# A change to a kernel

A Trainium2 kernel in Tile. Each change is traced through the code before it is run; then its result is given, and at the end why.

## The inputs

From the reference program:

~~~python
D_MODEL = 1024
BATCH = 1
SEQ = 128
DEPTH = 2
DEC_BATCH = 1
DEC_SEQ = 1024
PAST_LEN = 256
F32 = jnp.float32
GRID_W = 64
N_HEADS = 8
N_KV = 2
HEAD_DIM = 64
Q_GROUP = N_HEADS // N_KV
ATT_WIDTH = N_HEADS * HEAD_DIM
KV_WIDTH = N_KV * HEAD_DIM
ROPE_AXIS_DIM = HEAD_DIM // 2
ROPE_THETA = 10000.0
Q_BLOCK = 128
SC_WIDTH = D_MODEL - ATT_WIDTH
CONV_WIDTH = 3
C_HEADS = 8
C_DK = D_MODEL // C_HEADS
C_DV = D_MODEL // C_HEADS
C_WIDTH = C_HEADS * C_DK
CHUNK = 32
D_FF = 2816
N_ATTN_LAYERS = (DEPTH + 1) // 2
N_REC_LAYERS = DEPTH // 2
EVEN_IN_WIDTH = ATT_WIDTH + 2 * KV_WIDTH + 3 * SC_WIDTH
EVEN_SPLITS = (ATT_WIDTH, ATT_WIDTH + KV_WIDTH, ATT_WIDTH + 2 * KV_WIDTH,
               ATT_WIDTH + 2 * KV_WIDTH + SC_WIDTH, ATT_WIDTH + 2 * KV_WIDTH + 2 * SC_WIDTH)
ALPHA = (2 * DEPTH) ** 0.25
BETA = (8 * DEPTH) ** -0.25
EPS = 1e-6
kernel_name = 'hybrid_diffusion_prefix_trunk_step'
_drawn_inputs = setup_inputs
def setup_inputs(seed: int = 0) -> dict:
    key = jax.random.key(seed)
    ks = jax.random.split(key, 25)
    def nrm(idx, shape, scale):
        return jax.random.normal(ks[idx], shape, F32) * scale
    d_in = D_MODEL ** -0.5
    return {
        'x_prompt': nrm(0, (BATCH, SEQ, D_MODEL), 1.0),
        'x_sample': nrm(1, (DEC_BATCH, DEC_SEQ, D_MODEL), 1.0),
        'cache_k': nrm(2, (DEC_BATCH, N_ATTN_LAYERS, PAST_LEN, N_KV, HEAD_DIM), 1.0),
        'cache_v': nrm(3, (DEC_BATCH, N_ATTN_LAYERS, PAST_LEN, N_KV, HEAD_DIM), 1.0),
        'state_hgrn': nrm(4, (DEC_BATCH, N_REC_LAYERS, 2, C_HEADS, C_DK, C_DV), 0.5),
        'c': nrm(5, (DEC_BATCH, D_MODEL), 1.0),
        'c_ctx': nrm(6, (D_MODEL,), 1.0),
        'w_mod': nrm(7, (DEPTH, D_MODEL, 6 * D_MODEL), 0.5 * d_in),
        'b_mod': nrm(8, (DEPTH, 6 * D_MODEL), 0.02),
        'ln1_g': 1.0 + nrm(9, (DEPTH, D_MODEL), 0.02),
        'ln1_b': nrm(10, (DEPTH, D_MODEL), 0.02),
        'ln2_g': 1.0 + nrm(11, (DEPTH, D_MODEL), 0.02),
        'ln2_b': nrm(12, (DEPTH, D_MODEL), 0.02),
        'attn_w_in': nrm(13, (N_ATTN_LAYERS, D_MODEL, EVEN_IN_WIDTH), d_in),
        'attn_q_gain': 1.0 + nrm(14, (N_ATTN_LAYERS, HEAD_DIM), 0.02),
        'attn_k_gain': 1.0 + nrm(15, (N_ATTN_LAYERS, HEAD_DIM), 0.02),
        'sconv_w': nrm(16, (N_ATTN_LAYERS, CONV_WIDTH, SC_WIDTH), CONV_WIDTH ** -0.5),
        'attn_w_out': nrm(17, (N_ATTN_LAYERS, ATT_WIDTH + SC_WIDTH, D_MODEL), (ATT_WIDTH + SC_WIDTH) ** -0.5 * BETA),
        'hgrn_w_in': nrm(18, (N_REC_LAYERS, D_MODEL, 5 * C_WIDTH), d_in),
        'hgrn_lb_logits': nrm(19, (DEPTH, 2, C_WIDTH), 0.5),
        'hgrn_norm_g': 1.0 + nrm(20, (N_REC_LAYERS, C_DV), 0.02),
        'hgrn_w_out': nrm(21, (N_REC_LAYERS, C_WIDTH, D_MODEL), C_WIDTH ** -0.5 * BETA),
        'ffn_w_up': nrm(22, (DEPTH, D_MODEL, 2 * D_FF), d_in),
        'ffn_conv_w': nrm(23, (DEPTH, CONV_WIDTH, 2 * D_FF), CONV_WIDTH ** -0.5),
        'ffn_w_down': nrm(24, (DEPTH, D_FF, D_MODEL), D_FF ** -0.5 * BETA),
    }
def setup_inputs(seed=0):
    import zlib
    import numpy as np
    out = dict(_drawn_inputs(seed))
    spreads = {}
    factors = {'cache_k': 8.0,
     'cache_v': 8.0,
     'state_hgrn': 8.0,
     'attn_q_gain': 8.0,
     'attn_k_gain': 9.023,
     'hgrn_norm_g': 48.764}
    for name, (base, spread) in spreads.items():
        noise = np.random.default_rng([zlib.crc32(name.encode()), seed]).standard_normal(out[name].shape)
        drawn = base * np.exp(spread * noise) if base else spread * noise
        out[name] = jnp.asarray(drawn.astype(out[name].dtype))
    for name, factor in factors.items():
        out[name] = (out[name] * factor).astype(out[name].dtype)
    return out
~~~

## The kernel

This version passes the check below. Parts that the changes do not touch are left out, as marked.

~~~python
from contextlib import ExitStack
import numpy as np
import concourse.bass as bass
import concourse.tile as tile
from concourse import mybir
from concourse.masks import make_identity
F32 = mybir.dt.float32
F32R = mybir.dt.float32r
U8 = mybir.dt.uint8
I32 = mybir.dt.int32
AF = mybir.ActivationFunctionType
ALU = mybir.AluOpType
ET = mybir.EngineType
ALL = {ET.PE, ET.Activation, ET.Pool, ET.DVE, ET.SP}
AX = mybir.AxisListType
PSUM = bass.MemoryType.PSUM
P = 128
D = 1024
KT = 8
NT = 9
NTOK = 1152
FF = 2816
NF = 22
DEPTH = 2
ALPHA = float((2 * DEPTH) ** 0.25)
EPS = 1e-6
GRID_W = 64
HD = 64
PW = 1160
# ... lines 30 to 35 stand in the diff
    [(1, 768, 770, 384)],
]
FGROUPS = [[0, 1], [2, 3, 4, 5], [6, 7, 8, 9], [10, 11, 12, 13], [14, 15, 16, 17], [18, 19, 20, 21]]
def r32(ap):
    return ap.bitcast(F32)
def oidx(t):
    return 0 if t == 0 else 129 + 128 * (t - 1)
def hsegs(c, padded):
    return [(cond, h0 if padded else y0, n) for cond, y0, h0, n in GSEG[c]]
FILL = {"arrays": 2, "level": 4, "state": 2, "out": 4}
EARLY = 3
class Halves:
    def __init__(self, halves):
        self.halves = halves
    def ks(self, k, kk, c0, n):
        return self.halves[k // 4][:, k % 4:k % 4 + kk, c0:c0 + n]
    def k(self, k, c0, n):
        return self.halves[k // 4][:, k % 4, c0:c0 + n]
def build(tc, ins, outs, consts):
    nc = tc.nc
    ctx = ExitStack()
    mm = nc.tensor.matmul
    cst = ctx.enter_context(tc.tile_pool(name="cst", reuse_waits="tile", bufs=1))
    wp = ctx.enter_context(tc.tile_pool(name="wp", reuse_waits="tile", bufs=1))
    hp = ctx.enter_context(tc.tile_pool(name="hp", reuse_waits="tile", bufs=1))
    dp = ctx.enter_context(tc.tile_pool(name="dp", bufs=1, space=bass.MemoryType.DRAM))
    def mm3(ps, l, r, start, stop):
        mm(ps, l[0], r[0], start=start, stop=False)
        mm(ps, l[0], r[1], start=False, stop=False)
        mm(ps, l[1], r[0], start=False, stop=stop)
    def wraw(src, a, b, ring=None):
        pool, bufs = ring or (wp, 2)
        raw = pool.tile([P, 1024], F32, tag="wraw", bufs=bufs, name="wraw")
        nc.sync.dma_start(raw[:, :a * b].rearrange("p (a b) -> p a b", b=b), src)
        return raw, a, b
    def wsplit(raw, a, b, ring=None, eng=None):
        n = a * b
        pool, bufs = ring or (wp, 3)
        hi = pool.tile([P, 1024], F32R, tag="whi", bufs=bufs, name="whi")
        lo = pool.tile([P, 1024], F32R, tag="wlo", bufs=bufs, name="wlo")
        nc.scalar.activation(hi[:, :n], raw[:, :n], AF.Copy)
        (eng or nc.gpsimd).tensor_tensor(lo[:, :n], raw[:, :n], r32(hi[:, :n]), op=ALU.subtract)
        return (hi[:, :n].rearrange("p (a b) -> p a b", b=b),
                lo[:, :n].rearrange("p (a b) -> p a b", b=b))
    def wload(src, a, b, ring=None, eng=None):
        return wsplit(*wraw(src, a, b), ring, eng)
    def wcols(w, c0, n=P):
        return w[:, c0:c0 + n].rearrange("(k p) f -> p k f", p=P)
# ... lines 84 to 95 left out
    fcw = cst.tile([P, 264], F32, name="fcw")
    sil = cst.tile([P, 2, KT], F32, name="sil")
    mods = cst.tile([P, 2, 2, 48], F32, name="mods")
    s1 = cst.tile([P, 2, KT], F32, name="s1")
    hgb = cst.tile([P, 2, 2, 2, 2, KT], F32, name="hgb")
    lbc = cst.tile([P, 2, 16], F32, name="lbc")
    gd = [[dp.tile([2, D], F32, name=f"gd{l}{a}") for a in range(2)] for l in range(2)]
    def mod_col(l, cond, j, k):
        return mods[:, l, cond, j * KT + k:j * KT + k + 1]
    def mod_chunk(l, f0, psp, tag):
# ... lines 106 to 109 left out
        pending.append(finish)
    def mod_pieces(l, f0, psp, tag):
        wm = ins["w_mod"][l].rearrange("(k p) f -> p k f", p=P)
        raws = {}
        def load(a):
            raws[a] = accp.tile([P, 1024], F32, tag="mraw", bufs=2, name="mraw")
            nc.sync.dma_start(raws[a].rearrange("p (a b) -> p a b", b=512), wm[:, 2 * a:2 * a + 2, f0:f0 + 512])
        def compute(a):
            if a == 0:
                raws["acc"] = accp.tile([P, 2, 512], F32, tag="macc", bufs=mbufs, name="macc")
            acc, raw = raws["acc"], raws.pop(a)
# ... lines 121 to 128 left out
        def finish():
            c0 = f0 // P
# ... lines 131 to 140 left out
    def mod_finish(keep=0):
        while len(pending) > keep:
            pending.pop(0)()
    def gate_store(l, j):
        for cond in range(2):
            nc.sync.dma_start(gd[l][j // 3][cond].rearrange("(k p) -> p k", p=P), mods[:, l, cond, j * KT:(j + 1) * KT])
# ... lines 147 to 149 left out
    def new_h(padded=True):
        hT = tuple(Halves([hp.tile([P, 4, PW], F32R, tag=f"h{q}{a}", name=f"h{q}{a}") for a in range(2)])
# ... lines 152 to 167 left out
    def ln_stats(z, small, two=False):
        st = small.tile([P, 2, 6], F32, tag="bst", bufs=3, name="bst")
        mv = small.tile([P, 4], F32, tag="bmv", bufs=3, name="bmv")
        for hf in range(2):
# ... lines 172 to 183 left out
        nc.vector.scalar_tensor_tensor(z, p2, 1.0, z if other is None else other, op0=ALU.mult, op1=ALU.add,
                                       accum_out=mv[:, 0:1])
        nc.vector.tensor_scalar(mv[:, 1:2], mv[:, 0:1], -1.0 / D, None, op0=ALU.mult)
        nc.scalar.activation(p2 if junk is None else junk, z, AF.Square, bias=mv[:, 1:2], accum_out=mv[:, 2:3])
# ... lines 188 to 193 left out
    def affine_rows(pool, l, i):
        gb = pool.tile([P, 2, D], F32, tag="gb", name="gb")
        for a, name in enumerate(("ln2_g", "ln2_b") if i else ("ln1_g", "ln1_b")):
            nc.sync.dma_start(gb[:, a, :], ins[name][l].partition_broadcast(P))
        return gb
# ... lines 199 to 201 left out
    def ln_affine(xn, gb, out, dst, eng=None):
# ... lines 203 to 206 left out
    def ln_out(c, xns, l, i, bank, tmp, hT, segs, ks=range(0, KT, 2)):
        for k0 in ks:
            t2 = tmp()[:, :768].rearrange("p (a b) -> p a b", b=384)
# ... lines 210 to 224 left out
            for cond, h0, n in segs:
                hi = hT[0].ks(k0, 2, h0, n)
                lo = hT[1].ks(k0, 2, h0, n)
# ... lines 228 to 231 left out
    pu = qk.enter_context(tc.tile_pool(name="puA", reuse_waits="tile", bufs=1, space=PSUM))
    w_in = ins["attn_w_in"][0]
    hT = new_h()
    def bank(name):
        return pd.tile([P, 512], F32, tag="d", name=name)
    with ExitStack() as st:
        pd = st.enter_context(tc.tile_pool(name="pdS", reuse_waits="tile", bufs=5, space=PSUM))
        sp = st.enter_context(tc.tile_pool(name="sp", reuse_waits="tile", bufs=1))
# ... lines 240 to 249 left out
        ps = bank("psA")
# ... lines 251 to 259 left out
        def load_x(q):
            cols = slice(q * 256, (q + 1) * 256)
            xq.append(sp.tile([P, NT, 256], F32, tag="xq", bufs=3, name="xq"))
# ... lines 263 to 266 left out
        def modulation(b):
            parts = []
            for a in range(2):
                raw = sp.tile([P, 4, 2, P], F32, tag="mr", bufs=6, name="mr")
                for j in range(2):
                    nc.sync.dma_start(raw[:, :, j, :], wm[:, 4 * a:4 * a + 4, j, b * P:(b + 1) * P])
                hi = sp.tile([P, 4, 256], F32R, tag="mhi", bufs=4, name="mhi")
# ... lines 274 to 295 left out
            ht = sp.tile([P, NTOK], F32, tag="ht", bufs=2, name="ht")
# ... lines 297 to 327 left out
        ps = bank("psB")
        nc.tensor.transpose(ps[:, 0:P], rB, ident)
        nc.vector.tensor_copy(colB, ps[:, 0:P])
        ps = bank("psC")
# ... lines 332 to 349 left out
    av = ap.enter_context(tc.tile_pool(name="av", reuse_waits="tile", bufs=1))
# ... lines 351 to 358 left out
        ps = pu.tile([P, 3, 512], F32, tag="u", name="psu")
# ... lines 360 to 365 left out
    with ExitStack() as st:
        wk = st.enter_context(tc.tile_pool(name="wk", reuse_waits="tile", bufs=1))
        st.enter_context(qk)
        pus = [st.enter_context(tc.tile_pool(name="puA2", reuse_waits="tile", bufs=1, space=PSUM)), pu]
        pd = st.enter_context(tc.tile_pool(name="pdA", reuse_waits="tile", bufs=2, space=PSUM))
        def work(shape, tag, bufs=2):
# ... lines 372 to 381 left out
        for a, src in enumerate(("cache_k", "cache_v")):
# ... lines 383 to 472 left out
    sp_ = ap.enter_context(tc.tile_pool(name="scp", reuse_waits="tile", bufs=1))
    sc32 = sp_.tile([P, 4, SW], F32, name="sc32")
    with ExitStack() as st:
        wk = st.enter_context(tc.tile_pool(name="wkc", reuse_waits="tile", bufs=1))
        accp, mbufs = wk, 2
        pu = st.enter_context(tc.tile_pool(name="puC0", reuse_waits="tile", bufs=2, space=PSUM))
        pd = st.enter_context(tc.tile_pool(name="pdC0", reuse_waits="tile", bufs=2, space=PSUM))
# ... lines 480 to 487 left out
            pr = wk.tile([P, 3, IW], F32, tag="pr", bufs=1, name="pr")
# ... lines 489 to 503 left out
    with ExitStack() as st:
        at = st.enter_context(tc.tile_pool(name="at", reuse_waits="tile", bufs=1))
        pB = st.enter_context(tc.tile_pool(name="pB", reuse_waits="tile", bufs=8, space=PSUM))
        def bank(name):
            return pB.tile([P, 512], F32, tag="b", name=name)
# ... lines 509 to 515 left out
        steps = pieces
# ... lines 517 to 522 left out
            qs = wp.tile([P, 1024], F32, tag="wraw", bufs=2, name="qs").rearrange(
                "p (h a d) -> p h a d", a=2, d=HD)
# ... lines 525 to 607 left out
            PT = wp.tile([P, 1024], F32R, tag=("wlo", "whi")[turn["kt"] % 2], bufs=3, name="PT").rearrange(
                "p (a b) -> p a b", b=512)
            PTs[i] = PT
            if i % 5 == 5 - 1:
                p32 = wp.tile([P, 1024], F32, tag="wraw", bufs=2, name="p32")[:, :512]
# ... lines 613 to 693 left out
        for a, b in ((768, SW), (384, 768), (0, 384)):
            for j in range(4):
                hi = rhsb[0][:, j, a:b]
# ... lines 697 to 701 left out
    xd = [dp.tile([NTOK, D], F32, name=f"xd{n}") for n in range(2)]
    sd = [dp.tile([NF, P, SW], F32, name=f"sd{n}") for n in range(2)]
    xh = [dp.tile([NTOK, D], F32, name=f"xh{n}") for n in range(2)]
    ogd = dp.tile([8, P, NTOK], F32, name="ogd")
    ypool = {}
    def open_y(n):
        ypool["st"] = ExitStack()
        ypool["p"] = ypool["st"].enter_context(tc.tile_pool(name=f"yp{n}", reuse_waits="tile", bufs=1, side="right"))
    def new_y():
        return [ypool["p"].tile([P, D], F32, tag=f"y{t}", name=f"y{t}") for t in range(NT)]
    def cond_of(t):
        return 0 if t == 0 else 1
    def rows_of(x, t):
        return x[t * P:(t + 1) * P, :]
    def out_projection():
        wk = prj.enter_context(tc.tile_pool(name="wk3", reuse_waits="tile", bufs=1))
        pt_ = prj.enter_context(tc.tile_pool(name="ptB", reuse_waits="tile", bufs=2, space=PSUM))
        pd = prj.enter_context(tc.tile_pool(name="pdB", reuse_waits="tile", bufs=3, space=PSUM))
        ln_scales(0, 0)
        hT = rhsA
        w_out = ins["attn_w_out"][0]
        def w_unit(n):
            hf, kk = n // 4, n % 4
# ... lines 725 to 736 left out
        def tmp():
            return wk.tile([P, 768], F32, tag="ht", bufs=2, name="ht")
# ... lines 739 to 743 left out
        todo, pss = [], {}
        def products(t, hf):
            o = oidx(t)
            if hf == 0:
                pss[t] = pd.tile([P, 2, 512], F32, tag="d", name="psd")
            for k in range(KT):
                w = units[4 * hf + k // 2]
                mm3(pss[t][:, hf, :], (rhsA[0].k(k, o, P), rhsA[1].k(k, o, P)),
                    (w[0][:, k % 2, :], w[1][:, k % 2, :]), k == 0, k == KT - 1)
# ... lines 753 to 777 left out
    wpre = []
    def up_cols(l, n):
        return wcols(ins["ffn_w_up"][l], (n // 2 if n % 2 else NF + n // 2) * P), KT, P
    def ffn_raws(l):
        wpre.extend(wraw(*up_cols(l, n)) for n in range(2))
    def ffn_splits(l, n, eng=None):
        for _ in range(n):
            wpre.append(wsplit(*wpre.pop(0), eng=eng))
    def down_unit(l, u):
        w_dn = ins["ffn_w_down"][l].rearrange("(f p) d -> p f d", p=P)
        f0, hf = (0, u) if u < 2 else (2 + 4 * ((u - 2) // 4) + 2 * (u % 2), (u - 2) // 2 % 2)
        return w_dn[:, f0:f0 + 2, hf * 512:(hf + 1) * 512], 2, 512
    def ffn_up(l, hT, mod_list, xdst, steps, y, dw):
        with ExitStack() as st:
            fp = st.enter_context(tc.tile_pool(name=f"fp{l}", reuse_waits="tile", bufs=1))
            nonlocal accp, mbufs
            accp, mbufs = fp, 2
            pd = st.enter_context(tc.tile_pool(name=f"pdF{l}", reuse_waits="tile", bufs=2, space=PSUM))
            pu = st.enter_context(tc.tile_pool(name=f"puF{l}", reuse_waits="tile", bufs=2, space=PSUM))
            N = 2 * NF
            ws = {0: wpre.pop(0), 1: wpre.pop(0)}
            raws = {2: wraw(*up_cols(l, 2))}
            pss, cvs, pieces = {}, {}, []
            def bank():
                return pd.tile([P, 512], F32, tag="d", name="psl")
            def tmp():
                return fp.tile([P, 768], F32, tag="ht", bufs=2, name="ht")
            def products(n, order):
                if n not in pss:
                    pss[n] = pu.tile([P, 3, 512], F32, tag="u", name="psu")
                w, ps = ws[n], pss[n]
                for c, k in order:
                    a = c * OW
                    mm3(ps[:, c, :IW], (w[0][:, k, :], w[1][:, k, :]),
                        (hT[0].k(k, a, IW), hT[1].k(k, a, IW)), k == 0, k == KT - 1)
            def conv(n):
                ps, f = pss.pop(n), n // 2 if n % 2 else NF + n // 2
                t = fp.tile([P, SW], F32, tag="cv", bufs=4, name="cv")
                t3 = t.rearrange("p (a b) -> p a b", b=OW)
                cw = [fcw[:, l * 132 + q * 44 + f:l * 132 + q * 44 + f + 1] for q in range(3)]
                if n == N - 1:
                    last = fp.tile([P, 3, IW], F32, tag="last", name="last")
                    nc.scalar.activation(last, ps[:, :, :IW], AF.Copy)
                    ps = last
                nc.scalar.activation(t3, ps[:, :, 1:1 + OW], AF.Copy, scale=cw[1])
                nc.vector.scalar_tensor_tensor(t3, ps[:, :, 0:OW], cw[0], t3, op0=ALU.mult, op1=ALU.add)
                nc.vector.scalar_tensor_tensor(t3, ps[:, :, 2:2 + OW], cw[2], t3, op0=ALU.mult, op1=ALU.add)
                if n % 2 == 0:
                    nc.scalar.activation(t, t, AF.Silu)
                else:
                    nc.vector.tensor_tensor(t, t, cvs[n - 1], op=ALU.mult)
                cvs[n] = t
            def order(c):
                return [(c, k) for k in range(KT)]
            def store(n):
                if n > 0 and n % 2:
                    nc.sync.dma_start(sd[l][n // 2], cvs.pop(n))
                    cvs.pop(n - 1)
            def prepare(n):
                if n + 3 < N:
                    raws[n + 3] = wraw(*up_cols(l, n + 3))
                elif n + 3 - N < 2:
                    raws[n + 3] = wraw(*down_unit(l, n + 3 - N))
                if n + 2 < N:
                    ws[n + 2] = wsplit(*raws.pop(n + 2))
            def mods_ahead():
                for a in range(2):
                    if not pieces and mod_list:
                        fs = mod_pieces(*mod_list.pop(0), pd, "d")
                        pieces.extend([(fs, b) for b in range(4)])
                    if pieces:
                        fs, b = pieces.pop(0)
                        fs[0](b)
                        ready.append((fs, b))
            ready, ends = [], []
            gb = affine_rows(fp, l, 0)
            for n in range(N):
                while ends and ends[0][0] <= n - 2:
                    ends.pop(0)[1]()
                if n == 0:
                    for c in (2, 1, 0):
                        todo = steps.get(c - 1, [])
                        for x in range(2):
                            for kh in range(2):
                                products(x, order(c)[4 * kh:4 * kh + 4])
                                if todo:
                                    todo.pop(0)(bank, tmp)
                    nc.scalar.activation(gb, gb, AF.Copy, scale=ALPHA)
                elif n > 1:
                    products(n, order(2) + order(1) + order(0) if n < N - 1 else
                             [(c, 4 * kh + k) for kh in range(2) for c in (2, 1, 0) for k in range(4)])
                ws.pop(n)
                store(n - 2)
                if n == N - 1:
                    for u in range(2):
                        dws[u] = wsplit(*raws.pop(N + u))
                if n:
                    conv(n - 1)
                prepare(n)
                for fs, b in ready:
                    fs[1](b)
                    if b == 3:
                        ends.append((n, fs[2]))
                ready.clear()
                if 2 <= n <= 18 and n % 2 == 0:
                    t = NT - n // 2
                    residual(y[t], gb, (nc.gpsimd, nc.gpsimd))
                if 4 <= n <= 20 and n % 2 == 0:
                    t = NT + 1 - n // 2
                    nc.sync.dma_start(rows_of(xdst, t), y[t])
                if n >= 1:
                    mods_ahead()
                if n == 32:
                    gate_store(l, 5)
                if n == N - 4:
                    for a in range(2):
                        sraws.append(sraw(l, a, dw))
                if n == N - 1:
                    for f in range(2):
                        split_s(l, f, dw)
                if l == 0 and n == 20:
                    gate_store(1, 2)
            conv(N - 1)
            store(N - 1)
# ... lines 902 to 910 stand in the diff
        gi = next(i for i, grp in enumerate(FGROUPS) if f in grp)
        n, a = f - FGROUPS[gi][0], gi % 2
# ... lines 913 to 922 stand in the diff
            lp = st.enter_context(tc.tile_pool(name=f"lp{l}", reuse_waits="tile", bufs=1))
            pl = st.enter_context(tc.tile_pool(name=f"plF{l}", reuse_waits="tile", bufs=2, space=PSUM))
            su = st.enter_context(ExitStack())
            pd = su.enter_context(tc.tile_pool(name=f"pdD{l}", reuse_waits="tile", bufs=6, space=PSUM))
            y = new_y()
            NU = NF
            us, raws = dws, {}
            def split_unit(u):
                us[u] = wsplit(*raws.pop(u), (lp, 3) if u in (5, 6, 7, 8, 12, 13, 14, 18, 19, 20) else None)
            def raw_unit(u):
                if u < NU:
                    raws[u] = wraw(*down_unit(l, u))
            def lbank():
                return pl.tile([P, 512], F32, tag="l", name="psl")
            def x1_tile():
                return lp.tile([P, D], F32, tag="xx", bufs=2, name="x1")
            rows = lp.tile([P, 2, D], F32, name="rows")
            def products(ps, gi, t, units):
                o = oidx(t)
                s, m = parts[gi], len(FGROUPS[gi])
                for n in range(m):
                    w = us[units[n // 2]]
                    mm3(ps, (s[0].k(n, o, P), s[1].k(n, o, P)), (w[0][:, n % 2, :], w[1][:, n % 2, :]),
                        n == 0, n == m - 1)
            later, xxs, gb = [], {}, None
            def x1_pair(n):
                if n < 18:
                    xx = x1_tile()
# ... lines 951 to 960 stand in the diff
                    units = [hf] if gi == 0 else [4 * gi - 2 + 2 * hf, 4 * gi - 1 + 2 * hf]
                    nxt = [2, 3] if units == [1] else [] if gi == 0 else [units[0] + 2, units[0] + 3]
                    last = gi == len(FGROUPS) - 2
                    if last and hf:
                        nxt += [units[0] + 4]
                    for t in range(NT - 1, -1, -1):
                        ps = pd.tile([P, 512], F32, tag="d", name="psd")
                        products(ps, gi, t, units)
                        if gi == 0:
                            nc.scalar.activation(y[t][:, cols], ps, AF.Copy)
                        else:
                            nc.vector.tensor_tensor(y[t][:, cols], y[t][:, cols], ps, op=ALU.add)
                        if t in (8, 6, 3) and nxt:
                            u = nxt.pop(0)
                            split_unit(u)
                            raw_unit(u + 2)
                        if t in (7, 5, 4, 2) and nf < FGROUPS[gi + 1][-1] + 1 and (t > 3 or gi == 0):
                            if gi == 0 or nf < FGROUPS[gi + 1][0] + 2 * (hf + 1):
                                split_s(l, nf, dw)
                                nf += 1
                        if gi == 1 and t == 1 and hf == 0:
# ... lines 982 to 988 stand in the diff
                            n = 9 * hf + NT - 1 - t
                            if n % 2 == 0:
                                x1_pair(n + 2)
                            nc.gpsimd.tensor_tensor(yy, yy, rows[:, cond_of(t), cols], op=ALU.mult)
                            later.append((yy, xxs.pop(n)))
                            if len(later) > 2:
                                a, b = later.pop(0)
                                nc.vector.tensor_tensor(a, a, b, op=ALU.add)
            for a, b in later:
                nc.vector.tensor_tensor(a, a, b, op=ALU.add)
            su.close()
            pw = st.enter_context(tc.tile_pool(name=f"pwF{l}", reuse_waits="tile", bufs=3, space=PSUM))
            gi = len(FGROUPS) - 1
            todo, behind, end = [], [], None
            def settle(t):
# ... lines 1004 to 1008 left out
                behind = tail(t, y, gb, x1_tile, lbank, lp, todo)
            for t in range(NT - 1, -1, -1):
                ps = pw.tile([P, 2, 512], F32, tag="w", name="psw")
                products(ps[:, 0, :], gi, t, [NU - 4, NU - 3])
                if t == NT - 1:
# ... lines 1014 to 1016 left out
                if todo:
                    todo.pop(0)()
                products(ps[:, 1, :], gi, t, [NU - 2, NU - 1])
                if todo:
                    todo.pop(0)()
                p2 = ps.rearrange("p a b -> p (a b)")
                nc.vector.tensor_tensor(p2, p2, rows[:, cond_of(t), :], op=ALU.mult)
                end = ln_sums(y[t], p2, lp)
# ... lines 1025 to 1031 left out
    def tail0(t, y, gb, x1_tile, bank, lp, todo):
        if t == NT - 1:
            ln_scales(0, 1)
            state["h"] = tuple(Halves([hp.tile([P, 4, PW], F32R, tag=f"h{q}0", name=f"h{q}0"),
                                       parts[len(FGROUPS) - 1][q].halves[0]]) for q in range(2))
        if t % 3 == 0:
            c = t // 3
            fs = [lambda bank, tmp, k0=k0: ln_out(c, y[3 * c:3 * c + 3], 0, 1, bank, tmp, state["h"], hsegs(c, False),
                                                  (k0,)) for k0 in range(0, KT, 2)]
            def tmp():
                return lp.tile([P, 768], F32, tag="ht", bufs=2, name="ht")
            n = (0, 3, 4)[c]
            later0.extend(fs[n:])
            now = [lambda f=f: f(bank, tmp) for f in fs[:n]]
            if c:
                todo.append(lambda: None)
            now[2:2] = [lambda: None] * (c == 2)
            todo += now
        return []
    state = {}
    region = ExitStack()
    region.enter_context(tc.manual_schedule(engines=ALL))
    open_y(0)
    y = new_y()
    prj = ExitStack()
    steps = {0: out_projection()}
    prj.close()
    dwx = ExitStack()
    dw = dwx.enter_context(tc.tile_pool(name="dw", reuse_waits="tile", bufs=1))
    ffn_up(0, rhsA, mod_todo + [(1, f0) for f0 in range(512, 6144, 512)], xd[0], steps, y, dw)
    w_in = ins["hgrn_w_in"][0]
    def first_raw(n):
        w0.append(wraw(wcols(w_in, (0, 1024, 3072)[n]), KT, P))
# ... lines 1065 to 1071 left out
    hT = state["h"]
    gpx, gsx, psx = ExitStack(), ExitStack(), ExitStack()
    gp = gpx.enter_context(tc.tile_pool(name="gp", reuse_waits="tile", bufs=1))
    gs = gsx.enter_context(tc.tile_pool(name="gs", reuse_waits="tile", bufs=1))
    pm = psx.enter_context(tc.tile_pool(name="pmG", reuse_waits="tile", bufs=2, space=PSUM))
    pp = psx.enter_context(tc.tile_pool(name="ppG", reuse_waits="tile", bufs=2, space=PSUM))
    psc = psx.enter_context(tc.tile_pool(name="pscG", reuse_waits="tile", bufs=4, space=PSUM))
# ... lines 1079 to 1090 left out
        ps = pp.tile([P, 512], F32, tag="p", name="psp")
# ... lines 1092 to 1111 left out
    def t3(ap):
        return ap.rearrange("p (a b) -> p a b", b=P)
    class Head:
# ... lines 1115 to 1186 left out
        def level(self, lv, c):
# ... lines 1188 to 1192 left out
            for q3 in range(3):
                c0 = c * 384 + q3 * P
# ... lines 1195 to 1197 left out
            for half, arrs in ((0, slice(0, 2)), (1, slice(2, 4))):
                x = X[:, arrs, cols].rearrange("p a (n s r) -> p a n s r", s=2, r=hh)[:, :, :, half, :]
                eng = nc.vector if half else nc.gpsimd
# ... lines 1201 to 1274 left out
        hi, lo = (q.ks(a, n, c * 384, 384) for q in hT)
        nc.scalar.activation(hi, r32(lo), AF.Copy)
        eng.tensor_tensor(lo, r32(lo), r32(hi), op=ALU.subtract)
# ... lines 1278 to 1303 left out
    wts, raws = {}, {}
    def raw_of(n):
        raws[n] = wraw(wcols(w_in, seq[n][0]), KT, P) if n < NS else out_raw(n - NS)
    def split_of(n):
        wts[n] = wsplit(*raws.pop(n), eng=nc.vector)
# ... lines 1309 to 1326 left out
    def early():
        for t in range(NT - 1, -1, -1):
            pss = [pp.tile([P, 512], F32, tag="p", name="pse") for _ in range(2)]
# ... lines 1330 to 1338 left out
    todo = projections()
# ... lines 1340 to 1342 left out
        for _ in range(n):
# ... lines 1344 to 1355 left out
    def tmp():
        ring["h"] += 1
        return hts[ring["h"] % 2]
# ... lines 1359 to 1381 left out
    rp = rsx.enter_context(tc.tile_pool(name="rp", reuse_waits="tile", bufs=1, side="right"))
    gb = affine_rows(rp, 0, 1)
    nc.scalar.activation(gb, gb, AF.Copy, scale=ALPHA)
    rest = list(range(NT - 1, -1, -1))
    def residual_steps(n):
        ts = [rest.pop(0) for _ in range(min(n, len(rest)))]
# ... lines 1388 to 1401 left out
        for _ in chunk_steps(wf[0], hd.ev_f(1) if n == 0 else evf, c):
# ... lines 1403 to 1415 left out
    for h in range(8):
# ... lines 1417 to 1420 left out
        steps = end_of(pq(h + 1)) - 6 * FILL["state"] if nh else end_of(pg(7))
# ... lines 1422 to 1430 left out
        if h == 7:
# ... lines 1432 to 1436 left out
            wq = wqx.enter_context(tc.tile_pool(name="wq", reuse_waits="tile", bufs=1, side="right"))
# ... lines 1438 to 1489 left out
        next(res, None)
# ... lines 1491 to 1496 left out
        for _ in res:
            pass
    gpx.close()
    prj = ExitStack()
    wk = prj.enter_context(tc.tile_pool(name="wkH", reuse_waits="tile", bufs=1))
    units = {}
    def out_unit(h, raw):
        units[h] = flat(wsplit(*raw, (wk, 4) if h < 7 else None, nc.vector if h % 2 else None))
# ... lines 1505 to 1510 left out
    for _ in todo:
        pass
    psx.close()
    def recurrence_out():
        pt_ = prj.enter_context(tc.tile_pool(name="ptH", reuse_waits="tile", bufs=2, space=PSUM))
        pd = prj.enter_context(tc.tile_pool(name="pdH", reuse_waits="tile", bufs=3, space=PSUM))
        def pbank():
            return pt_.tile([P, 512], F32, tag="t", name="psl")
        def tmp():
            return wk.tile([P, 768], F32, tag="ht", bufs=2, name="ht")
        def normalized(c):
            return [lambda bank, tmp, k0=k0: ln_out(c, y[3 * c:3 * c + 3], 1, 0, bank, tmp, hT, hsegs(c, True), (k0,))
                    for k0 in range(0, KT, 2)]
        todo, end, xs = [], None, []
        def load_x(t):
            xx = wk.tile([P, D], F32, tag="wraw", bufs=3, name="xx")
            nc.sync.dma_start(xx, rows_of(xh[1], t))
            xs.append(xx)
        load_x(8)
        for t in range(NT - 1, -1, -1):
# ... lines 1531 to 1534 left out
            ps = pd.tile([P, 2, 512], F32, tag="d", name="psd")
            for hf in range(2):
                cols = slice(hf * 512, (hf + 1) * 512)
                for h in range(EARLY, 8):
                    w = units[h]
                    mm3(ps[:, hf, :], (hT[0].k(h, t * P, P), hT[1].k(h, t * P, P)), (w[0][:, cols], w[1][:, cols]),
                        h == EARLY, h == 7)
                if hf == 0 and end:
                    end()
                    if t % 3 == 2:
                        todo += normalized((t + 1) // 3)
                elif todo:
                    todo.pop(0)(pbank, tmp)
                if hf and todo and t < 2:
                    todo.pop(0)(pbank, tmp)
            p2, xx = ps.rearrange("p a b -> p (a b)"), xs.pop(0)
            nc.vector.tensor_tensor(p2, p2, y[t], op=ALU.add)
            nc.vector.tensor_tensor(p2, p2, rows[:, cond_of(t), :], op=ALU.mult)
            end = ln_sums(y[t], p2, wk, xx, xx)
            if t < 2:
                ffn_splits(1, 1, nc.vector)
            for q in hT:
                for half in q.halves:
                    if t in (8, 0):
                        zero_pads(half, PADS[2:] if t else PADS[:2])
        end()
        return todo + normalized(0)
    steps = {0: recurrence_out()}
    prj.close()
    wqx.close()
    def tail1(t, y, gb, x1_tile, bank, lp, todo):
        dst = outs[0][0] if t == 0 else outs[1][0, (t - 1) * P:t * P, :]
# ... lines 1567 to 1575 stand in the diff
    region.close()
    ctx.close()
def _tables():
    n = 1024
    row = np.repeat(np.arange(n // GRID_W, dtype=np.float32), GRID_W)
    col = np.tile(np.arange(GRID_W, dtype=np.float32), n // GRID_W)
    inv = np.power(np.float32(10000.0), -np.arange(0, 32, 2, dtype=np.float32) / np.float32(32)).astype(np.float32)
    ang = np.concatenate([row[:, None] * inv, col[:, None] * inv], axis=-1).astype(np.float32)
    c, s = np.cos(ang), np.sin(ang)
    ct = np.concatenate([c[:, :16], c[:, :16], c[:, 16:], c[:, 16:]], axis=-1)
    stb = np.concatenate([-s[:, :16], s[:, :16], -s[:, 16:], s[:, 16:]], axis=-1)
    def lay(a):
        a = np.concatenate([a, a], axis=-1).reshape(8, 128, 128).transpose(1, 0, 2)
        return np.ascontiguousarray(a.astype(np.float32))
    i = np.arange(128)
# ... lines 1591 to 1598 left out
def kernel(**inputs):
# ... lines 1600 to 1611 left out
    for i, (shape, dtype) in enumerate(_OUTS):
        dt = mybir.dt.from_np(np.dtype(dtype))
        outs.append(nc.dram_tensor(f"out_{i}_dram", shape, dt, kind="ExternalOutput").ap())
# ... lines 1615 to 1617 left out
    return tuple(r.results[0][f"out_{i}_dram"] for i in range(len(_OUTS)))
~~~

## The check

Each version is built for the chip and then run in the instruction-level simulator with its race detector on. The run must end, and the outputs must be finite and agree with the reference within bounds. A version can fail by a data race, a semaphore race, a deadlock, NaN or inf, wrong values, a read of memory that it has not written, or a refusal by the build. The simulator fills memory that was never written with NaN and refuses most reads of bytes that still belong to an earlier tile. Tile gives a tile its slot at its first write; tiles of one tag take their slots in the order in which the code first writes them, while other ready work may be reordered; a deadlock over slots is found when the kernel is built.

## Change 1, to the kernel above

~~~diff
--- before.py
+++ after.py
@@ -30,6 +30,8 @@
 IW = 388
 OW = 386
 SW = 3 * OW
+HW = 580
+HO = HW - 2
 GSEG = [
     [(0, 0, 1, 128), (1, 128, 130, 256)],
     [(1, 384, 386, 384)],
@@ -902,9 +904,235 @@
             for _, f in ends:
                 f()
     sraws = []
+    def ffn_up_fast(l, hT, steps, y):
+        N0 = 6
+        fs = ExitStack()
+        fp = fs.enter_context(tc.tile_pool(name=f"fq{l}", reuse_waits="tile", bufs=1))
+        first, fgs = ExitStack(), ExitStack()
+        fg = fgs.enter_context(tc.tile_pool(name=f"fg{l}", reuse_waits="tile", bufs=1))
+        pd = first.enter_context(tc.tile_pool(name=f"pdF{l}", reuse_waits="tile", bufs=2, space=PSUM))
+        pu = first.enter_context(tc.tile_pool(name=f"puF{l}", reuse_waits="tile", bufs=2, space=PSUM))
+        ws = {0: wpre.pop(0), 1: wpre.pop(0)}
+        raws = {2: wraw(*up_cols(l, 2))}
+        pss, cvs = {}, {}
+        def bank():
+            return pd.tile([P, 512], F32, tag="d", name="psl")
+        def tmp():
+            return fg.tile([P, 768], F32, tag="ht", bufs=2, name="ht")
+        def taps(f):
+            return [fcw[:, l * 132 + q * 44 + f:l * 132 + q * 44 + f + 1] for q in range(3)]
+        def products(n, order):
+            if n not in pss:
+                pss[n] = pu.tile([P, 3, 512], F32, tag="u", name="psu")
+            w, ps = ws[n], pss[n]
+            for c, k in order:
+                a = c * OW
+                mm3(ps[:, c, :IW], (w[0][:, k, :], w[1][:, k, :]),
+                    (hT[0].k(k, a, IW), hT[1].k(k, a, IW)), k == 0, k == KT - 1)
+        def conv(n):
+            ps = pss.pop(n)
+            t = fp.tile([P, 1160], F32, tag="t", bufs=3, name="cv")[:, :SW]
+            t3 = t.rearrange("p (a b) -> p a b", b=OW)
+            cw = taps(n // 2 if n % 2 else NF + n // 2)
+            nc.scalar.activation(t3, ps[:, :, 1:1 + OW], AF.Copy, scale=cw[1])
+            nc.vector.scalar_tensor_tensor(t3, ps[:, :, 0:OW], cw[0], t3, op0=ALU.mult, op1=ALU.add)
+            nc.vector.scalar_tensor_tensor(t3, ps[:, :, 2:2 + OW], cw[2], t3, op0=ALU.mult, op1=ALU.add)
+            if n % 2 == 0:
+                nc.scalar.activation(t, t, AF.Silu)
+            else:
+                nc.vector.tensor_tensor(t, t, cvs.pop(n - 1), op=ALU.mult)
+            cvs[n] = t
+        tp, ts, held = None, {}, None
+        def put(n, j, x, eng):
+            hi, lo = (ts[n][q][:, j, :] for q in range(2))
+            nc.scalar.activation(hi, x, AF.Copy)
+            eng.tensor_tensor(lo, x, r32(hi), op=ALU.subtract)
+        def sums(j):
+            b = []
+            for a, c0 in ((0, 0), (0, HW - 2), (1, 0), (1, HW - 2)):
+                x = fp.tile([P, HW], F32, tag="S", bufs=4, name="b")
+                nc.vector.tensor_tensor(x, *(r32(hT[q].k(4 * a + j, c0, HW)) for q in range(2)), op=ALU.add)
+                b.append(x)
+            b11, b12, b21, b22 = b
+            nc.vector.tensor_tensor(b11, b12, b11, op=ALU.subtract)
+            put(1, j, b11, nc.gpsimd)
+            nc.vector.tensor_tensor(held[:, j, :], b22, b12, op=ALU.subtract)
+            nc.vector.tensor_tensor(b22, b22, b11, op=ALU.subtract)
+            put(2, j, b22, nc.gpsimd)
+            nc.vector.tensor_tensor(b21, b21, b22, op=ALU.subtract)
+            put(4, j, b21, nc.gpsimd)
+        for n in range(N0):
+            if n == 0:
+                for c in (2, 1, 0):
+                    todo = steps.get(c - 1, [])
+                    for x in range(2):
+                        for kh in range(2):
+                            products(x, [(c, 4 * kh + k) for k in range(4)])
+                            if todo:
+                                todo.pop(0)(bank, tmp)
+            elif n > 1:
+                products(n, [(c, k) for c in (2, 1, 0) for k in range(KT)])
+            ws.pop(n)
+            if n > 2 and n % 2:
+                nc.sync.dma_start(sd[l][n // 2 - 1], cvs.pop(n - 2))
+            if n:
+                conv(n - 1)
+            if n + 3 < N0 + 2:
+                raws[n + 3] = wraw(*up_cols(l, n + 3))
+            if n + 2 < N0:
+                ws[n + 2] = wsplit(*raws.pop(n + 2))
+            if n == 0:
+                for t in range(NT - 1, -1, -1):
+                    nc.sync.dma_start(rows_of(xd[l], t), y[t])
+                ypool["st"].close()
+            if n == 1:
+                fgs.close()
+                tps = ExitStack()
+                tp = tps.enter_context(tc.tile_pool(name=f"tp{l}", reuse_waits="tile", bufs=1, side="right"))
+                for m in (1, 2, 4):
+                    ts[m] = [tp.tile([P, 4, HW], F32R, tag=f"T{m}{q}", name=f"T{m}{q}") for q in range(2)]
+                ts[3] = [hT[q].halves[0][:, :, HW:2 * HW] for q in range(2)]
+                held = tp.tile([P, 4, HW], F32, tag="u", bufs=2, name="held")
+            if 1 <= n <= 4:
+                sums(n - 1)
+        conv(N0 - 1)
+        first.close()
+        for j in range(4):
+            put(3, j, held[:, j, :], nc.vector)
+        pq = fs.enter_context(tc.tile_pool(name=f"pq{l}", reuse_waits="tile", bufs=4, space=PSUM))
+        P0, NP = N0 // 2, NF
+        NO = 7 * (NP - P0)
+        wts, S, pr = {}, {}, {P0: (raws.pop(N0 + 1)[0], raws.pop(N0)[0])}
+        def pair_raws(p):
+            if p < NP:
+                pr[p] = tuple(wraw(*up_cols(l, 2 * p + 1 - x))[0] for x in range(2))
+        def weight_sums(p, part):
+            a, b = pr[p]
+            a11, a12, a21, a22 = a[:, :512], a[:, 512:], b[:, :512], b[:, 512:]
+            if part == 0:
+                S[p] = [fp.tile([P, HW], F32, tag="S", bufs=4, name="S")[:, :512] for _ in range(4)]
+                nc.vector.tensor_tensor(S[p][0], a21, a22, op=ALU.add)
+                nc.vector.tensor_tensor(S[p][1], S[p][0], a11, op=ALU.subtract)
+            else:
+                nc.vector.tensor_tensor(S[p][2], a11, a21, op=ALU.subtract)
+                nc.vector.tensor_tensor(S[p][3], a12, S[p][1], op=ALU.subtract)
+        def operand(o):
+            if o >= NO:
+                return
+            p, q = P0 + o // 7, o % 7
+            if q == 1:
+                weight_sums(p, 0)
+            if q == 2:
+                weight_sums(p, 1)
+            a, b = pr[p]
+            src = (a[:, :512], None, None, None, a[:, 512:], b[:, 512:], None)[q]
+            if src is None:
+                src = S[p][{1: 1, 2: 2, 3: 0, 6: 3}[q]]
+            if o % 2 == 0:
+                wts[o // 2] = [wp.tile([P, 1024], F32R, tag=tag, bufs=3, name=tag) for tag in ("whi", "wlo")]
+            hi, lo = (w[:, 512 * (o % 2):512 * (o % 2) + 512] for w in wts[o // 2])
+            nc.scalar.activation(hi, src, AF.Copy)
+            nc.gpsimd.tensor_tensor(lo, src, r32(hi), op=ALU.subtract)
+            if q == 5:
+                pair_raws(p + 1)
+        def moving(q, k, c0):
+            if q in (0, 4, 6):
+                return [hT[x].k(k + (4 if q else 0), (HW - 2 if q == 6 else 0) + c0, HW // 2) for x in range(2)]
+            m = {1: 2, 2: 3, 3: 1, 5: 4}[q]
+            return [ts[m][x][:, k, c0:c0 + HW // 2] for x in range(2)]
+        def product(o, ps):
+            q = o % 7
+            w = [x[:, 512 * (o % 2):512 * (o % 2) + 512].rearrange("p (k f) -> p k f", f=P) for x in wts[o // 2]]
+            for a in range(2):
+                for k in range(4):
+                    mm3(ps[:, a, :HW // 2], (w[0][:, k, :], w[1][:, k, :]), moving(q, k, a * (HW // 2)),
+                        k == 0, k == 3)
+        def two(ap):
+            return ap.rearrange("p (a b) -> p a b", b=HW // 2)
+        def conv_first(p, x, u):
+            t = fp.tile([P, 1160], F32, tag="t", bufs=3, name="t")[:, :2 * HO].rearrange("p (a b) -> p a b", b=HO)
+            nc.scalar.activation(t, u[:, :, 1:1 + HO], AF.Copy, scale=taps(p + NF * x)[1])
+            return t
+        def conv_rest(p, x, u, t):
+            for c0 in (0, 2):
+                nc.vector.scalar_tensor_tensor(t, u[:, :, c0:c0 + HO], taps(p + NF * x)[c0], t, op0=ALU.mult,
+                                               op1=ALU.add)
+        def keep(p, t):
+            nc.sync.dma_start(sd[l][p][:, :2 * HO].rearrange("p (a b) -> p a b", b=HO), t)
+        for o in range(4):
+            operand(o)
+        nc.sync.dma_start(sd[l][P0 - 1], cvs.pop(N0 - 1))
+        old = None
+        for p in range(P0, NP):
+            last = p == NP - 1
+            u = tp.tile([P, 4, HW], F32, tag="u", bufs=2, name="u")
+            us = [u[:, 2 * x:2 * x + 2, :] for x in range(2)]
+            e1 = fp.tile([P, HW], F32, tag="e1", name="e1")
+            for q in range(7):
+                o = 7 * (p - P0) + q
+                operand(o + 4)
+                if last and q == 2:
+                    for x in range(2):
+                        raws[x] = wraw(*down_unit(l, x))
+                if last and q == 4:
+                    for f in range(2):
+                        raw = tp.tile([P, 4, HW], F32, tag=f"T1{f}", name="sraw").rearrange(
+                            "p a b -> p (a b)")[:, :2 * HO]
+                        nc.sync.dma_start(raw, sd[l][f][:, :2 * HO])
+                        sraws.append(raw)
+                if last and q == 4:
+                    dws[0] = wsplit(*raws.pop(0))
+                if last and q == 6:
+                    split_s(l, 0, None)
+                    split_s(l, 1, None)
+                ps = pq.tile([P, 2, 512], F32, tag="q", name="psq")
+                if old and q == 0:
+                    old["t2"] = conv_first(p - 1, 1, old["us"][1])
+                    conv_rest(p - 1, 1, old["us"][1], old["t2"])
+                    old["t1"] = conv_first(p - 1, 0, old["us"][0])
+                if old and q == 1:
+                    nc.scalar.activation(old["t2"], old["t2"], AF.Silu)
+                    conv_rest(p - 1, 0, old["us"][0], old["t1"])
+                if old and q == 2:
+                    nc.vector.tensor_tensor(old["t1"], old["t1"], old["t2"], op=ALU.mult)
+                if old and q == 3:
+                    keep(p - 1, old["t1"])
+                    if last:
+                        gate_store(l, 5)
+                product(o, ps)
+                add = nc.vector.tensor_tensor
+                b, e = ps[:, :, :HW // 2], two(e1)
+                c11, c12, c21, c22 = (two(u[:, x, :]) for x in range(4))
+                if q == 0:
+                    nc.scalar.activation(e, b, AF.Copy)
+                elif q == 1:
+                    add(c12, e, b, op=ALU.add)
+                elif q == 2:
+                    add(c21, c12, b, op=ALU.add)
+                elif q == 3:
+                    add(c22, c21, b, op=ALU.add)
+                    add(c12, c12, b, op=ALU.add)
+                elif q == 4:
+                    add(c11, e, b, op=ALU.add)
+                elif q == 5:
+                    add(c21, c21, b, op=ALU.add)
+                elif q == 6:
+                    add(c12, c12, b, op=ALU.add)
+            old = {"us": us}
+        dws[1] = wsplit(*raws.pop(1))
+        t2 = conv_first(NP - 1, 1, us[1])
+        conv_rest(NP - 1, 1, us[1], t2)
+        t1 = conv_first(NP - 1, 0, us[0])
+        nc.scalar.activation(t2, t2, AF.Silu)
+        conv_rest(NP - 1, 0, us[0], t1)
+        nc.vector.tensor_tensor(t1, t1, t2, op=ALU.mult)
+        keep(NP - 1, t1)
+        tps.close()
+        fs.close()
+        open_y(2)
     def sraw(l, f, pool):
-        raw = pool.tile([P, SW], F32, tag="sraw", bufs=2, name="sraw")
-        nc.sync.dma_start(raw, sd[l][f])
+        raw = pool.tile([P, 2 * HO], F32, tag="sraw", bufs=2, name="sraw")
+        nc.sync.dma_start(raw, sd[l][f][:, :2 * HO])
         return raw
     dws, parts = {}, {}
     def split_s(l, f, dw):
@@ -913,10 +1141,10 @@
         if n == 0:
             parts[gi] = [Halves([hp.tile([P, 4, PW], F32R, tag=f"h{q}{a}", name=f"s{q}{a}")]) for q in range(2)]
         raw = sraws.pop(0)
-        hi, lo = (p.k(n, 0, SW) for p in parts[gi])
+        hi, lo = (p.k(n, 0, 2 * HO) for p in parts[gi])
         nc.scalar.activation(hi, raw, AF.Copy)
         nc.vector.tensor_tensor(lo, raw, r32(hi), op=ALU.subtract)
-        if f + 2 < NF:
+        if dw and f + 2 < NF:
             sraws.append(sraw(l, f + 2, dw))
     def ffn_down(l, xsrc, dw, tail, pre):
         with ExitStack() as st:
@@ -951,10 +1179,29 @@
                     for a in range(2):
                         hf, t = (n + a) // 9, NT - 1 - (n + a) % 9
                         xxs[n + a] = xx[:, a * 512:(a + 1) * 512]
-                        nc.sync.dma_start(xxs[n + a], rows_of(xsrc, t)[:, hf * 512:(hf + 1) * 512])
-            nf, nu = 2, 2
+                        nc.sync.dma_start(xxs[n + a], rows_of(xsum, t)[:, hf * 512:(hf + 1) * 512])
+            nf = 2
             raw_unit(2)
             raw_unit(3)
+            while len(sraws) < 2:
+                sraws.append(sraw(l, 2 + len(sraws), dw))
+            stream, xsum = [], xsrc
+            if l:
+                gb = affine_rows(lp, l, 0)
+                nc.scalar.activation(gb, gb, AF.Copy, scale=ALPHA)
+                xsum = xh[1]
+                def residual_of(t, gb):
+                    x = x1_tile()
+                    nc.sync.dma_start(x, rows_of(xsrc, t))
+                    yield
+                    yield
+                    for a, op in enumerate((ALU.mult, ALU.add)):
+                        nc.gpsimd.tensor_tensor(x, x, gb[:, a, :], op=op)
+                        yield
+                    yield
+                    nc.sync.dma_start(rows_of(xsum, t), x)
+                    yield
+                stream = [s for t in range(NT - 1, -1, -1) for s in (residual_of(t, gb),) * 6]
             for gi, grp in enumerate(FGROUPS[:-1]):
                 for hf in range(2):
                     cols = slice(hf * 512, (hf + 1) * 512)
@@ -982,7 +1229,9 @@
                             gate_load(l, 5, rows)
                         if gi == len(FGROUPS) - 3 and t == 1 and hf:
                             x1_pair(0)
-                        if gi == 1 and t == 1 and hf and l:
+                        if gi and stream:
+                            next(stream.pop(0))
+                        if last and l and t == 8 and hf == 0:
                             gb = affine_rows(lp, l, 1)
                         if last:
                             yy = y[t][:, cols]
@@ -1567,9 +1816,9 @@
         v, g = nc.vector, nc.gpsimd
         eng = [(slice(0, 512), (v, v)), (slice(512, D), (v, g))] if t == 0 else [(slice(0, D), (v, g))]
         return [lambda: ln_affine(y[t], gb, x1_tile(), dst, eng)]
+    ffn_up_fast(1, hT, steps, y)
     dwx = ExitStack()
     dw = dwx.enter_context(tc.tile_pool(name="dw1", reuse_waits="tile", bufs=1))
-    ffn_up(1, hT, [], xd[1], steps, y, dw)
     ffn_down(1, xd[1], dw, tail1, {})
     ypool["st"].close()
     dwx.close()
~~~

### Trace

1. Hunks in order.
- Constants `HW = 580`, `HO = 578`.
- New `ffn_up_fast`: pools `fq1`, `fg1`, `tp1` (right side), PSUM `pdF1`/`puF1`, then `pq1`. It reuses tags `wraw`, `whi`, `wlo`, `h00`, `h10`.
- `sraw` and `split_s`: width 1158 becomes 1156, and `dw` may be None.
- `ffn_down`: refill of `sraws`, a residual stream through tag `xx` and DRAM `xh[1]`, and `gb` loaded twice.
- Caller: the fast function replaces `ffn_up(1, ...)`, before `dw1` opens.

2. Are widths right? Padded columns run from 1 to 1153. The halves start at 0 and 578 and are 580 wide, so the last column read is 1157 < `PW` = 1160. The convolution gives 578 outputs per half, so 1156. The last read in `ffn_down` is `oidx(8)` + 128 = 1025 + 128 = 1153. The old path in this layer read `hT` through 772 + 388 = 1160, so columns 1154 to 1157 already had to be written. The widths close.

3. Is the seven-product algebra right? `pr[3]` is `(raws[7], raws[6])`: n=7 is column 3, n=6 is NF+3, so `a` is the value and `b` the gate. S[0]=a21+a22, S[1]=S[0]-a11, S[2]=a11-a21, S[3]=a12-S[1].
   `sums` gives T1=b12-b11, `held`=b22-b12=T3, T2=b22-T1, and T4 stored as b21-T2. That is the negative of Winograd's T4, and `add(c21, c21, b)` adds where Winograd subtracts.
   Pairings: q0 a11·b11, q1 S[1]·T2, q2 S[2]·T3, q3 S[0]·T1, q4 a12·b21, q5 a22·T4', q6 S[3]·b22; `moving`'s map {1:2, 2:3, 3:1, 5:4} agrees. Then c12=P1+q1, c21=c12+q2, c22=c21+q3, c12+=q3, c11=P1+q4, c21+=q5, c12+=q6. This is the right product. Silu falls on `us[1]`, whose taps are `p + NF`, as in the old even n.

4. Does writing `ts[3]` into `hT` destroy live data? It covers columns 580 to 1159 of half 0. Afterwards half 0 is read only by q=0, columns 0 to 579 (`c0` 0 and 290), and by q=2 through `ts[3]`. q=4 and q=6 read `k + 4`, half 1. The writes come after the n=5 products and all `sums`. No overlap.

5. Ring `wraw`, 2 slots. raws 3 to 7 load at n=0 to 4, each after the split of the raw two earlier (raws[6] at n=3, ws[4] at n=2). Slots then hold 6 and 7. `pair_raws(p + 1)` follows the q=5 operand; q=6 reads only S[3], formed at q=2, so both raws are dead. At the last pair the q=5 operand is issued at trip q=1, and `raws[x] = wraw(*down_unit(l, x))` comes at q=2. Closed.

6. Ring `whi`/`wlo`, 3 slots, two operands each. At even o, `operand(o + 4)` first writes pair o/2+2 and needs the slot of o/2-1, last read by product o-1, already issued. Last trips: o=126..132, pairs 64, 65, 66. `dws[0]` at o=130 needs pair 64, finished at 129. `dws[1]` after the loop needs pair 65, finished at 131. Pair 66 is half written and only that half is read.

7. Tag `S`, 4 slots. `S[p+1][0]` and `[1]` are written at trip q=4 of p; their predecessors were read by operands 3 and 1 and by `weight_sums` part 1, all issued. `S[p+1][3]` is written at trip q=5; the old one was read by operand 6, issued at trip 2. Tag `t`, 3 slots: conv(3) takes t0's slot after conv(1) used it; conv(4) takes t1's after its store at n=3; conv(5) takes t2's after conv(3) read it. Tag `u`: `held` takes one slot, u(3) the other, u(4) waits for `put(3, ...)`; later u(p) waits for convolutions of p-2, issued during p-1. All releases precede their takers, so no slot cycle appears.

8. PSUM. `pdF1` is 2 banks and `puF1` 2×3, eight in all; `first.close()` precedes `pq1`, 4×2 banks. Each matmul of a product writes 290 columns in one bank. Every vector `add` has one PSUM input, as the Trainium skill's PSUM page requires; the GpSimd operands are all SBUF.

9. SBUF space. New peak, in tile sizes before Tile's padding: `tp` 6×9280 + 2×9280 = 74240; `fq1` 3×4640 + 4×2320 + 2320 = 25520; sum 99760 B. `hp` is 4×18560 = 74240 and `wp` 32768: 206768 B, so about 6,000 B of the about 208 KiB remain for `cst`. Does `cst` fit? Part of it is left out. The unchanged layer-0 `ffn_up` bounds it: y 36864, `fp0` at least 6144 + 18528 + 4656 + 8192 + mraw 8192 + macc 8192 = 53904, `dw` 2×4632 = 9264: 100032 B before the change over the same `hp`, `wp` and `cst`. Now `sraw` is 4624, making it 100016. The new peak is 256 B under a level known to fit. It needs y and `fg` gone: `ypool["st"].close()` runs at n=0 and `fgs.close()` at n=1 before `tp` opens. `gs` was opened above `gp` on one side, and `gpx.close()` is printed, so neither stays. Where `rsx` closes is left out.

10. Is y still needed after its pool closes? The deferred `steps` are consumed in n=0 at c=1, then y goes to `xd[1]` unmodified. `open_y(2)` runs after `tps.close()`, before `new_y()`. The residual is now rebuilt in `ffn_down`.

11. Residual stream. Each generator appears six times and yields six times: load, idle, mult, add, idle, store; no StopIteration. 54 steps over gi=1, 2, 3 at 18 trips each fill exactly. Are `xx` slots safe? Row t=0 loads at step 48 and stores at step 53. `x1_pair(0)` comes at gi=3, hf=1, t=1, step 52, and takes row 1's slot, stored at step 47. `x1_pair(2)` is in gi=4, after step 53. `x1_pair(0)` reads rows 8 and 7 of `xsum`, stored long before, under the same DRAM tile `xh[1]`, whose earlier readers `load_x` precede. `gb` is reloaded at gi=4, t=8, after its last reader at step 51; the generators carry it as an argument. `xsum` is bound before any call.

12. Hand-over. `tag=f"T1{f}"` matches `T10`/`T11`; T1 was last read at q=3, and the load is at q=4. `split_s` at q=6 replaces `h00`/`h10`; half 0 was last read by q=2 of the last pair. With `dw` None nothing is appended, so `while len(sraws) < 2` loads f=2 and 3, matching `nf = 2`. For layer 0, two are already queued. sd[1][0..2] come from the slow trips and 3..21 from `keep`. `gate_store(l, 5)` remains, ahead of `gate_load(l, 5, rows)`.

13. Weighing: no fault was met. The riskiest access is T3 written over `hT`, closed by `moving`, which limits half-0 reads to columns 0 to 579. The remaining doubts are space, bounded by layer 0, and the unseen residual and pool lines. Added rounding in the sums stays at fp32 scale with hi/lo splits. The forecast is a pass.

Verdict before the run: it passes the check (chance of passing: 82 in 100).

### Result

The version passed the check. It also gave the right result on a Trainium2 chip.

## Why change 1 passed

A near version produced NaN or inf:

~~~text
NonfiniteError: gd11_86 has 131072 nan elements, 100%
~~~

From that version to this one:

~~~diff
--- before.py
+++ after.py
@@ -1072,7 +1072,8 @@
                 o = 7 * (p - P0) + q
                 operand(o + 4)
-                if last and q == 3:
+                if last and q == 2:
                     for x in range(2):
                         raws[x] = wraw(*down_unit(l, x))
+                if last and q == 4:
                     for f in range(2):
                         raw = tp.tile([P, 4, HW], F32, tag=f"T1{f}", name="sraw").rearrange(
@@ -1097,4 +1098,6 @@
                 if old and q == 3:
                     keep(p - 1, old["t1"])
+                    if last:
+                        gate_store(l, 5)
                 product(o, ps)
                 add = nc.vector.tensor_tensor
@@ -1199,5 +1202,5 @@
                     nc.sync.dma_start(rows_of(xsum, t), x)
                     yield
-                stream = [s for t in range(NT) for s in (residual_of(t, gb),) * 6]
+                stream = [s for t in range(NT - 1, -1, -1) for s in (residual_of(t, gb),) * 6]
             for gi, grp in enumerate(FGROUPS[:-1]):
                 for hf in range(2):
~~~

The place most easily broken was the hand-over of the layer-1 gate through DRAM. The old `ffn_up` held `if n == 32:` with `gate_store(l, 5)`. Replacing the call `ffn_up(1, hT, [], ...)` drops that store for layer 1, while `ffn_down` still calls `gate_load(l, 5, rows)`. For l = 1, j = 5 the store goes to `gd[l][j // 3]`, which is `gd11`.

The near version lacked the store in `ffn_up_fast`. Its message names `gd11_86` with 131072 NaN elements, 100%. That is 128 × 1024, which fits one 1024-wide row read by all 128 partitions; `gate_load`'s body is not printed, so that shape is likely. The task's rule decides it: memory never written is NaN.

In the passing version `if last:` and `gate_store(l, 5)`, beside `keep(p - 1, old["t1"])` at q = 3 of the last pair, write the tile before `ffn_down` begins. The columns of `mods` it stores come from the layer-1 entries of the modulation list given to the layer-0 `ffn_up`. The near message, DRAM alone and wholly NaN, points to that missing store.

The write of T3 over half 0 also holds: apart from T3 itself, `moving` limits half-0 reads to columns 0 to 579 once T3 lies from 580 on.

The trace in hindsight. The forecast was right. Step 12 decided it: it kept `gate_store(l, 5)` ahead of `gate_load(l, 5, rows)`, though in one closing clause, and the weighing in step 13 named T3 as the riskiest access instead.

Step 6 is false in "o=126..132, pairs 64, 65, 66": 126 // 2 is 63, so the pairs are 63 to 66. The slots it gives for `dws` still hold: pair 64 ends at product 129, pair 65 at 131.

Step 9 rested on left-out lines for `cst` and for where `rsx` closes; the build settles the space doubt. Its sums, 206768, 100032 and 99760 B, recount correctly as tile sizes before padding.

To carry over. When a specialised copy replaces one call of a shared function, list every side store of the old body, such as a gate written to DRAM, and find for each later load the store that now writes that tile.
